# A change to a kernel

A Trainium2 kernel in Tile. Each change is traced through the code before it is run; then its result is given, and at the end why.

## The inputs

From the reference program:

~~~python
D_MODEL = 1024
BATCH = 1
SEQ = 256
DEPTH = 1
PLE_DIM = 256
MIX_WIDTH = D_MODEL
GDN_WIDTH = MIX_WIDTH // 2
HGRN_WIDTH = MIX_WIDTH - GDN_WIDTH
HEAD_DIM = 128
GDN_HEADS = GDN_WIDTH // HEAD_DIM
HGRN_HEADS = HGRN_WIDTH // HEAD_DIM
CONV_WIDTH = 4
GDN_CHUNK = 64
HGRN_CHUNK = 16
D_FF = 4 * D_MODEL
EPS = 1e-6
OFF_GDN_QKV = 0
OFF_GDN_Z = OFF_GDN_QKV + 3 * GDN_WIDTH
OFF_GDN_A = OFF_GDN_Z + GDN_WIDTH
OFF_GDN_B = OFF_GDN_A + GDN_HEADS
OFF_HG_F = OFF_GDN_B + GDN_HEADS
OFF_HG_I = OFF_HG_F + HGRN_WIDTH
OFF_HG_Q = OFF_HG_I + HGRN_WIDTH
OFF_HG_G = OFF_HG_Q + HGRN_WIDTH
IN_COLS = OFF_HG_G + HGRN_WIDTH
N_META = 16
D_MIX = D_MODEL
D_SC = D_MIX // 2
D_CF = D_MIX - D_SC
N_GROUPS_SC = 8
N_GROUPS_CF = 8
SC_WIDTH = 3
CF_WIDTH = 31
D_IN = 3 * D_SC + 2 * D_CF
PEER_HEADS = 8
PEER_N_KEYS = 128
PEER_N_EXPERTS = PEER_N_KEYS * PEER_N_KEYS
PEER_D_KEY = 256
PEER_D_HALF = PEER_D_KEY // 2
PEER_TOPK = 16
PEER_CHUNK = 256
_drawn_inputs = setup_inputs
def setup_inputs(seed=0):
    out = dict(first_inputs(seed))
    for name, value in second_inputs(seed + 1).items():
        if name != "x":
            out[name + "_2"] = value
    return out
def setup_inputs(seed=0):
    import zlib
    import numpy as np
    out = dict(_drawn_inputs(seed))
    spreads = {}
    factors = {'gdn_a_log': 3.465,
     'gdn_dt_bias': 7.044,
     'gdn_norm': 3.982,
     'hgrn_norm': 3.323,
     'post_mix_norm': 2.894,
     'pre_mlp_norm': 3.158,
     'post_mlp_norm': 9.367,
     'ple_norm': 17.365,
     'norm_mix_g_2': 3.244,
     'cf_conv_b_2': 10.276,
     'cf_ln_g_2': 26.144,
     'cf_ln_b_2': 25.012,
     'out_norm_g_sc_2': 29.18,
     'out_norm_g_cf_2': 25.795,
     'norm_ffn_g_2': 19.804,
     'final_norm_g_2': 8.018}
    for name, (base, spread) in spreads.items():
        noise = np.random.default_rng([zlib.crc32(name.encode()), seed]).standard_normal(out[name].shape)
        drawn = base * np.exp(spread * noise) if base else spread * noise
        out[name] = __import__('jax').numpy.asarray(drawn.astype(out[name].dtype))
    for name, factor in factors.items():
        out[name] = (out[name] * factor).astype(out[name].dtype)
    return out
~~~

## The kernel

This version passes the check below. Parts that the changes do not touch are left out, as marked.

~~~python
from contextlib import ExitStack
import concourse.bass as bass
import concourse.tile as tile
from concourse import mybir
from concourse._compat import with_exitstack
import concourse._compat as _compat
def _warn_once_fixed(msg, *args, **kwargs):
    pass
_compat.warn_once_per_call_stack = _warn_once_fixed
_compat.log.warn_once_per_call_stack = _warn_once_fixed
FT = mybir.dt.float32
FR = mybir.dt.float32r
BF = mybir.dt.bfloat16
I32 = mybir.dt.int32
U32 = mybir.dt.uint32
U16 = mybir.dt.uint16
AF = mybir.ActivationFunctionType
OP = mybir.AluOpType
AX = mybir.AxisListType
P = 128
T = 256
D = 1024
KT = D // P
EPS = 1e-6
NEG = -3.0e38
N_META = 16
TM = T + N_META
DBG = None
MARK = None
PRI = dict(mix=20000, tail=20000)
OPT = dict(lo="VVG", olo="V", mlo="V", gb=12, vdve=4, ring1=4, ring2=2, wq1=5, c31=(), stag=3, clo="G")
@with_exitstack
def body(ctx: ExitStack, tc: tile.TileContext, A, out):
    nc = tc.nc
    V, S, G, PE = nc.vector, nc.scalar, nc.gpsimd, nc.tensor
    def dbg(name, t, view=lambda o: o):
        if DBG is not None and name in DBG:
            nc.sync.dma_start(view(DBG[name]), t)
    def mark(label):
        if MARK is not None:
            MARK.append((nc.next_id(), label))
    def pool(cx, name, bufs=1, side="left"):
        return cx.enter_context(tc.tile_pool(name=name, bufs=bufs, side=side, reuse_waits="tile"))
    def psum(cx, name, bufs, side="left"):
        return cx.enter_context(tc.tile_pool(name=name, bufs=bufs, side=side, space=bass.MemoryType.PSUM))
    def bc(ap, n):
        return bass.AP(tensor=ap.tensor, offset=ap.offset, ap=[[0, P], [1, n]])
    consts = pool(ctx, "consts")
    resid = pool(ctx, "resid")
    small = pool(ctx, "small", 4)
    scratch = pool(ctx, "scratch", 2)
    wctx = ctx.enter_context(ExitStack())
    rings, turn = [], []
    def open_ring(cx, bufs):
        rings.append((pool(cx, "wraw", bufs, "right"), pool(cx, "wsplit", bufs, "right")))
        turn.extend([len(rings) - 1] * bufs)
    open_ring(wctx, OPT["ring1"])
    pmm = psum(ctx, "pmm", 4)
    mixps = ctx.enter_context(ExitStack())
# ... lines 60 to 62 left out
    for c in range(2):
        t = resid.tile([P, D], FT, name=f"h{c}")
        h.append(t)
    ident = consts.tile([P, P], FT, name="ident")
    upper = consts.tile([P, P], FT, name="upper")
    negm = consts.tile([P, P], FT, name="negm")
    lev = consts.tile([P, 8, P], BF, name="lev")
    ones = consts.tile([P, 1], FT, name="ones")
    mean512 = consts.tile([P, P], FT, name="mean512")
    mhalf = consts.tile([P, 8], FT, name="mhalf")
    cols = [consts.tile([P, P], FT, name=f"cols{i}") for i in range(3)]
    iota16 = consts.tile([P, 16], FT, name="iota16")
    adt = consts.tile([P, 8], FT, name="adt")
    gnorm = consts.tile([P, P], FT, name="gnorm")
    hnorm = consts.tile([P, P], FT, name="hnorm")
    ji = consts.tile([P, P], I32, name="ji")
    at = {}
    def mm(shape=(P, 512)):
        return pmm.tile(list(shape), FT, name="mm", tag="mm")
    def columns(i, part, q=nc.scalar):
        rows = scratch.tile([P, P], FT, name="rows", tag="jk")
        V.memset(rows, 0.0)
        r = 0
        for name, n in part:
            a = A[name]
            q.dma_start(rows[r:r + n, :], bass.AP(tensor=a.tensor, offset=a.offset, ap=[[P, n], [1, P]]))
            at[name] = (i, r)
            r += n
        pt = mm()
        PE.transpose(pt[:, :P], rows, ident)
        V.tensor_copy(cols[i], pt[:, :P])
    def col(name, i, n=1):
        b, r0 = at[name]
        return cols[b][:, r0 + i:r0 + i + n]
    with tc.high_priority(offset=50000):
        G.iota(ji, pattern=[[1, P]], base=0, channel_multiplier=-1)
        V.tensor_scalar(ident, ji, 0.0, None, op0=OP.is_equal)
# ... lines 100 to 105 left out
    def more_constants():
# ... lines 107 to 114 left out
        V.tensor_scalar(upper, ji, 0.0, None, op0=OP.is_ge)
        V.tensor_scalar(negm, upper, 1.0, 1.0e30, op0=OP.subtract, op1=OP.mult)
        tmp = scratch.tile([P, 5, P], I32, name="levt", tag="jk")
        strict, xf = tmp[:, 3, :].bitcast(FT), tmp[:, 4, :].bitcast(FT)
        V.tensor_scalar(strict, ji, 0.0, None, op0=OP.is_gt)
# ... lines 120 to 128 left out
        V.memset(mean512, 1.0 / 512)
        G.iota(iota16, pattern=[[1, 16]], base=0, channel_multiplier=0, allow_small_or_imprecise_dtypes=True)
    def gain(pl, name, tag, n=D):
        t = pl.tile([P, n], FT, name="gain", tag=tag)
        nc.sync.dma_start(t, bc(A[name], n))
        return t
    nlo = [0]
    def load_w(w, c0, n, kt=KT, k0=0, pat=None):
        raw, split = rings[turn[nlo[0] % len(turn)]]
        t = raw.tile([P, kt, n], FT, name="w", tag="w")
        nc.sync.dma_start(t, w.rearrange("(k p) n -> p k n", p=P)[:, k0:k0 + kt, c0:c0 + n])
        hi = split.tile([P, kt, n], FR, name="wh", tag="wh")
        S.copy(hi, t)
        lo = split.tile([P, kt, n], FR, name="wl", tag="wl")
        pat = pat or OPT["lo"]
        on_v = pat[nlo[0] % len(pat)] == "V"
        nlo[0] += 1
        if on_v:
            V.tensor_tensor(lo, t, hi.bitcast(FT), op=OP.subtract)
        else:
            for i in range(2):
                s_ = (slice(None), slice(i * kt // 2, (i + 1) * kt // 2)) if kt > 1 else (slice(None), 0, slice(i * n // 2, (i + 1) * n // 2))
                G.tensor_tensor(lo[s_], t[s_], hi[s_].bitcast(FT), op=OP.subtract)
        return hi, lo
    def mm3(ps, a, b, start, stop):
        for i, (x, y) in enumerate(((a[0], b[0]), (a[0], b[1]), (a[1], b[0]))):
            PE.matmul(ps, x, y, start=start and i == 0, stop=stop and i == 2)
    def rsqrt_of(ss, n, scale, np_=P):
        t = small.tile([P, n], FT, name="rs", tag=f"rs{n}")
        r_ = small.tile([P, n], FT, name="rr", tag=f"rr{n}")
        with tc.high_priority(offset=300000):
            G.tensor_scalar(t[:np_], ss[:np_], scale, EPS, op0=OP.mult, op1=OP.add)
            G.tensor_tensor(r_[:np_], t[:np_], mhalf[:np_, :n], op=OP.pow)
        return r_
    def row_rstd(x, n=D, np_=P):
        return sum_rstd([x[:, k:k + 512] for k in range(0, n, 512)], n, np_)
    def sum_rstd(parts, n=D, np_=P):
        ss = small.tile([P, 2], FT, name="ss", tag="ss")
        for i, x in enumerate(parts):
            jk = scratch.tile([P, 512], FT, name="jk", tag="sq")
            S.activation(jk[:np_], x, AF.Square, accum_out=ss[:np_, i:i + 1])
        with tc.high_priority(offset=300000):
            G.tensor_tensor(ss[:np_, 0:1], ss[:np_, 0:1], ss[:np_, 1:2], op=OP.add)
        return rsqrt_of(ss[:, 0:1], 1, 1.0 / n, np_)
    def head_rstd(x, scale):
        sq = scratch.tile([P, P], FT, name="sq", tag="sq")
        ss = small.tile([P, 4], FT, name="ss4")
        for b in range(4):
            S.activation(sq, x[:, b, :], AF.Square, accum_out=ss[:, b:b + 1])
        return rsqrt_of(ss, 4, scale)
    def transpose_in(dst, x, n, g=None, np_=P, c0=0, k_=0, alloc=None, start=0):
        hi, lo = dst
        for k0 in range(start, n, 4):
            m = min(4, n - k0)
# ... lines 183 to 195 left out
    def norm_T(dst, x, gname, np_=P, c0=0):
        r_ = row_rstd(x[:np_], np_=np_)
        xs = scratch.tile([P, D], FT, name="xs", tag="jk")
        V.tensor_scalar(xs[:np_], x[:np_], r_[:np_], None, op0=OP.mult)
        transpose_in(dst, xs, KT, g=col(gname, 0, 8), np_=np_, c0=c0)
    def pair(pl, shape, name, tag):
        return [pl.tile(shape, FR, name=f"{name}{i}", tag=f"{tag}{i}") for i in "hl"]
    def nat_part(ps, x, w, c0, k0, kn, first, last, by_tile=False, pat=None):
        steps = []
        for j in range(k0, k0 + kn, 2):
            wt = load_w(w, c0, 512, kt=2, k0=j, pat=pat)
            steps.append((wt, j))
        order = [(c, s_) for c in range(2) for s_ in steps] if by_tile else [(c, s_) for s_ in steps for c in range(2)]
        for c, (wt, j) in order:
            for k in range(j, j + 2):
                mm3(ps[c], [a[:, k, c * P:(c + 1) * P] for a in x], [a[:, k - j, :] for a in wt],
                    first and k == k0, last and k == k0 + kn - 1)
    def nat512(x, w, c0, by_tile=False, pat=None):
        ps = [mm() for c in range(2)]
        nat_part(ps, x, w, c0, 0, KT, True, True, by_tile, pat)
        return ps
    def trans_blocks(x, w, c0, nb, t0, n, evac, pat=None):
        for b0 in range(0, nb, 2):
            if n <= T:
                ps = mm((P, 2, T))
                outs = [ps[:, b, :n] for b in range(2)]
            else:
                outs = [mm()[:, :n] for b in range(2)]
            wt = [load_w(w, c0 + b0 * P, 2 * P, kt=4, k0=k, pat=pat) for k in (0, 4)]
            for b in range(2):
                for k in range(KT):
                    mm3(outs[b], [a[:, k % 4, b * P:(b + 1) * P] for a in wt[k // 4]], [a[:, k, t0:t0 + n] for a in x],
                        k == 0, k == KT - 1)
            evac(b0, ps[:, :, :n] if n <= T else outs)
    def post_norm_add(y, c, gt):
        yg = scratch.tile([P, 2, 512], FT, name="yg", tag="jk")
        for n in range(2):
            V.tensor_tensor(yg[:, n, :], y[n], gt[:, n * 512:(n + 1) * 512], op=OP.mult)
        r_ = sum_rstd(y)
        for n in range(2):
            ns = slice(n * 512, (n + 1) * 512)
            V.scalar_tensor_tensor(h[c][:, ns], yg[:, n, :], r_, h[c][:, ns], op0=OP.mult, op1=OP.add)
    def over_free(r_, np_=P, c0=0, ps=None):
        PE.matmul(ps[:, c0:c0 + np_], r_[:np_].to_broadcast([np_, P]), ident[:np_, :np_], start=True, stop=True)
    def head4(ap, n=P):
        return ap[:, :, None].to_broadcast([P, 4, n])
    def over(ap, n=4):
        return ap[:, None, :].to_broadcast([P, n, P])
    xp = pool(ctx, "xT", 1)
    def rows_(c):
        return slice(c * P, (c + 1) * P)
    mark("in")
    mixctx = ctx.enter_context(ExitStack())
    ain = pool(mixctx, "ain", 2)
    aout = pool(mixctx, "aout")
    xT = pair(xp, [P, KT, TM], "xT", "xT")
    r1, r1B = [], aout.tile([P, T], FT, name="r1B")
    for k in (0, 4):
        for c in range(2):
            transpose_in(xT, h[c], k + 4, g=col("pre_mix_norm", 0, 8), c0=c * P, start=k)
    for c in range(2):
        r_ = row_rstd(h[c])
        rk = consts.tile([P, 1], FT, name=f"r1{c}")
        G.tensor_copy(rk, r_)
        r1.append(rk)
    ps_ = mm()
    for c in range(2):
        over_free(r1[c], c0=c * P, ps=ps_)
    V.tensor_copy(r1B, ps_[:, :T])
    def over2(ap):
        return ap[:, None, :].to_broadcast([P, 2, T])
    w_in = A["w_in"][0]
    fT = aout.tile([P, 4, T], FT, name="fT")
    qT = aout.tile([P, 4, T], FT, name="qT")
    cv = aout.tile([P, 3, 4, T], FT, name="cv")
    z = [aout.tile([P, 512], FT, name=f"z{c}") for c in range(2)]
    ab = [aout.tile([P, 8], FT, name=f"ab{c}") for c in range(2)]
    iN = [aout.tile([P, 512], FT, name=f"iN{c}") for c in range(2)]
    gN = [aout.tile([P, 512], FT, name=f"gN{c}") for c in range(2)]
    def proj_f():
        trans_blocks(xT, w_in, 2056, 4, 0, T,
                     lambda b0, ps: V.tensor_tensor(fT[:, b0:b0 + 2, :], ps, over2(r1B), op=OP.mult))
    def proj_q():
        def ev(b0, ps):
            V.tensor_tensor(qT[:, b0:b0 + 2, :], ps, over2(r1B), op=OP.mult)
            S.activation(qT[:, b0:b0 + 2, :], qT[:, b0:b0 + 2, :], AF.Silu)
        trans_blocks(xT, w_in, 3080, 4, 0, T, ev)
    def conv(b0, ps):
        q = ain.tile([P, 2, T + 3], FT, name="qkvT")
        V.memset(q[:, :, 0:3], 0.0)
        V.tensor_tensor(q[:, :, 3:], ps, over2(r1B), op=OP.mult)
        for b in range(2):
            blk = b0 + b
            y = cv[:, blk // 4, blk % 4, :]
            S.activation(y, q[:, b, 0:T], AF.Copy, scale=col("gdn_conv", blk))
            for k in range(1, 4):
                V.scalar_tensor_tensor(y, q[:, b, k:k + T], col("gdn_conv", k * 12 + blk), y, op0=OP.mult, op1=OP.add)
        if b0 % 4 == 2:
            S.activation(cv[:, b0 // 4], cv[:, b0 // 4], AF.Silu)
    def proj_z(i):
        ps = [mm() for c in range(2)]
        for k0 in range(0, KT, 4):
# ... lines 298 to 308 left out
    def proj_i():
        for c, ps in enumerate(nat512(xT, w_in, 2568)):
            S.activation(iN[c], ps, AF.Copy, scale=r1[c])
    def proj_g():
        for c, ps in enumerate(nat512(xT, w_in, 3592)):
            S.activation(gN[c], ps, AF.Copy, scale=r1[c])
    mp = pool(mixctx, "mp")
    def g4(name="g"):
        return pg.tile([P, 4, P], FT, name=name, tag="g")
    def t4(name, c, pl=mp, tag=None):
        return pl.tile([P, 4, P], FT, name=f"{name}{c}", tag=f"{tag or name}{c}")
    C = range(2)
    H4 = range(4)
    def gdn():
        mark("gdn")
        ea = mp.tile([P, 4], FT, name="ea")
        S.activation(ea, adt[:, 0:4], AF.Exp)
        beta, gdec, u = [], [], []
        for c in C:
            b_ = mp.tile([P, 4], FT, name=f"beta{c}")
# ... lines 329 to 332 left out
        for c in C:
            t = mp.tile([P, 4], FT, name=f"sp0{c}")
            V.tensor_add(t, ab[c][:, 0:4], adt[:, 4:8])
            u_ = mp.tile([P, 4], FT, name=f"sp1{c}")
# ... lines 337 to 339 left out
        for c in C:
# ... lines 341 to 343 left out
            g_ = mp.tile([P, 4], FT, name=f"gdec{c}")
# ... lines 345 to 364 left out
        for c in C:
# ... lines 366 to 378 left out
            gc[c] = mp.tile([P, 4], FT, name=f"gc{c}")
# ... lines 380 to 429 left out
        S1 = mp.tile([P, 4, P], FT, name="S1", tag="nm0")
        for c in C:
# ... lines 432 to 437 left out
            else:
                eg = mp.tile([P, 4], FT, name="eg")
# ... lines 440 to 465 left out
            if c == 0:
                kt = mp.tile([P, 4], FT, name="kt")
# ... lines 468 to 475 left out
    def hgrn():
        mark("hgrn")
        lb = mp.tile([P, 4], FT, name="lb")
        olb = mp.tile([P, 4], FT, name="olb")
        lr = mp.tile([P, 4], FT, name="lr")
# ... lines 481 to 487 left out
        def t8(name, tag=None):
            return mp.tile([P, 4, T], FT, name=name, tag=tag or name)
        def by8(t):
            return t.rearrange("p h (c t) -> p (h c) t", c=2)
        kT, ca, cc, X_, W_ = [t8(n) for n in ("kT", "ca", "cc", "Xh", "Wh")]
        S.activation(X_, fT, AF.Abs)
        S.activation(X_, X_, AF.Exp, scale=-1.0)
        V.tensor_scalar(W_, fT, -1.0, 80.0, op0=OP.mult, op1=OP.min)
        S.activation(W_, W_, AF.Exp)
        V.tensor_tensor(W_, W_, head4(lb, T), op=OP.mult)
        S.activation(X_, X_, AF.Ln, bias=1.0)
        V.scalar_tensor_tensor(ca, fT, 0.0, X_, op0=OP.min, op1=OP.subtract)
        V.scalar_tensor_tensor(kT, fT, 0.0, X_, op0=OP.max, op1=OP.add)
        S.activation(kT, kT, AF.Exp, scale=-1.0)
        V.tensor_tensor(kT, kT, head4(olb, T), op=OP.mult)
        S.activation(X_, W_, AF.Ln, bias=1.0)
        V.tensor_add(ca, ca, X_)
        V.memset(cc, 0.0)
        att = mp.tile([P, 4, 2, P], FT, name="att", tag="fa")
        def sl(t, b, c):
            return t[:, b, c * P:(c + 1) * P]
        for c in C:
            pa = ph.tile([P, 4, P], FT, name="pa", tag="pa")
# ... lines 511 to 513 left out
        for l in range(7):
            s = 1 << l
            def halves(t):
                v_ = t.rearrange("p h (n two s) -> p (h n) two s", two=2, s=s)
                return v_[:, :, 0, :], v_[:, :, 1, :]
# ... lines 519 to 526 left out
            def right(t):
                return t.rearrange("p h (n two s) -> p h n two s", two=2, s=s)[:, :, :, 1, :]
            for c in C:
                pa = ph.tile([P, 4, P], FT, name="pa", tag="pa")
# ... lines 531 to 540 left out
    def hgrn_end(att, ca, cc, X_, W_, kT, sl):
# ... lines 542 to 545 left out
        pt = ph.tile([P, 4, P], FT, name="pa", tag="pa")
        for b in H4:
            PE.transpose(pt[:, b, :], sl(W_, b, 0), ident)
        ksn = mp.tile([P, 4, P], FT, name="ksn", tag="ca")
        S.copy(ksn, pt)
        p1 = ph.tile([P, 4, P], FT, name="pa", tag="pa")
        for b in H4:
            PE.matmul(p1[:, b, :], ksn[:, b, :], iN[0][:, b * P:(b + 1) * P], start=True, stop=True)
        S1h = mp.tile([P, 4, P], FT, name="S1h", tag="kT")
        S.copy(S1h, p1)
        os_ = []
        for c in C:
            po = ph.tile([P, 4, P], FT, name="pa", tag="pa")
# ... lines 559 to 562 left out
            o = mp.tile([P, 4, P], FT, name=f"ob{c}", tag=("cc", "Xh")[c])
# ... lines 564 to 588 left out
        st = hgrn()
# ... lines 590 to 605 left out
    with ExitStack() as mx:
# ... lines 607 to 612 left out
        steps = [(n, j, load_w(A["w_out"][0], n * 512, 512, kt=2, k0=j, pat=OPT["olo"])) for n in range(2) for j in (0, 2)]
# ... lines 614 to 618 left out
        r2B = mp1.tile([P, T], FT, name="r2B")
# ... lines 620 to 625 left out
        pT = [mp2.tile([P, 2, T], FR, name=f"p{i}", tag=i) for i in ("relu", "usq")]
        for c in C:
            pn = scratch.tile([P, 2 * P], FT, name="pn", tag="jk")
            nc.sync.dma_start(pn, A["p"][0, 0, rows_(c), :])
            transpose_in(pT, pn, 2, c0=c * P)
        wt = [load_w(A["w_ple_proj"][0], 0, D, kt=1, k0=k, pat=OPT["mlo"]) for k in range(2)]
        e = [mp1.tile([P, D], FT, name=f"e{c}", tag=f"e{c}") for c in C]
# ... lines 633 to 643 left out
        def relu2(uT, b0, ps):
# ... lines 645 to 650 left out
            r_ = mp2.tile([P, 2, T], FT, name="relu")
            V.scalar_tensor_tensor(r_, ps, 0.0, over2(r2B), op0=OP.max, op1=OP.mult)
            u_ = mp2.tile([P, 2, T], FT, name="usq")
# ... lines 654 to 657 left out
        acc = [pacc.tile([P, 2, 512], FT, name=f"dn{c}") for c in C]
        Q = 8
        uTs = []
        def up(q):
            uT = pair(mp2, [P, Q, T], "uT", "uT")
            uTs.append(uT)
            trans_blocks(xT, A["w_mlp_up"][0], q * Q * P, Q, 0, T, lambda b0, ps: relu2(uT, b0, ps), pat=OPT["mlo"])
        def down(q):
            def one(c, kk, wt):
                for n in range(2):
                    mm3(acc[c][:, n, :], [a[:, kk - q * Q, rows_(c)] for a in uTs[q]],
                        [a[:, 0, n * 512:(n + 1) * 512] for a in wt], kk == 0, kk == 31)
# ... lines 670 to 688 left out
        for c in C:
            post_norm_add([acc[c][:, n, :] for n in range(2)], c, gt)
            dbg("h2", h[c], lambda o: o[rows_(c)])
            transpose_in(xT, h[c], KT, c0=c * P)
        mark("gate")
        for n in range(2):
            ns = slice(n * 512, (n + 1) * 512)
            for c, ps in enumerate(nat512(xT, A["w_ple_gate"][0], n * 512, by_tile=n == 1, pat=OPT["mlo"])):
                sg = mp2.tile([P, 512], FT, name="sg", tag="relu")
                S.activation(sg, ps, AF.Sigmoid)
                V.tensor_mul(sg, sg, e[c][:, ns])
                V.tensor_add(h[c][:, ns], h[c][:, ns], sg)
        for c in C:
            dbg("h3", h[c], lambda o: o[rows_(c)])
    mlpps.close()
    mark("conv")
    wqp = pool(ctx, "wqp")
    wq = []
    def load_wq(pl, hd):
        t = pl.tile([P, KT, 2 * P], FT, name=f"wq{hd}")
        nc.sync.dma_start(t, A["peer_w_q_2"][0].rearrange("(k p) n -> p k n", p=P)[:, :, hd * 256:(hd + 1) * 256])
        wq.append(t)
    with ExitStack() as mx:
        mp1 = pool(mx, "cv")
        pcv = psum(mx, "pcv", 2, "right")
        pst = psum(mx, "pst", 1, "right")
        st, sums = pst.tile([P, 4, P], FT, name="st"), pst.tile([P, 8], FT, name="sums")
        skT = wqp.tile([P, 16, P], FT, name="skT")
        src = A["peer_sub_keys_2"][0].rearrange("h s n d -> n (h s) d")
        for i in range(4):
            sk = scratch.tile([P, 4, P], FT, name="sk", tag="jk")
            nc.sync.dma_start(sk, src[:, i * 4:(i + 1) * 4, :])
            pt = mm((P, 4, P))
            for k in range(4):
                PE.transpose(pt[:, k, :], sk[:, k, :], ident)
            S.copy(skT[:, i * 4:(i + 1) * 4, :], pt)
        M = N_META
        x2 = pair(xq, [P, KT, TM], "x2", "xT")
        mt = scratch.tile([P, D], FT, name="mt", tag="jk")
        nc.sync.dma_start(mt[:M], A["meta_tokens_2"])
        norm_T(x2, mt, "norm_mix_g_2", np_=M, c0=0)
        for c in C:
            norm_T(x2, h[c], "norm_mix_g_2", c0=M + c * P)
        w2 = A["w_in_2"][0]
        uc = mp1.tile([P, 4, 14 + TM], FT, name="uc")
        V.memset(uc[:, :, :14], 0.0)
        sg = mp1.tile([P, 4, TM], FT, name="sgg")
        def sgate(b0, ps):
            for i in range(2):
                S.activation(sg[:, b0 + i, :], ps[i], AF.Sigmoid)
        cf = mp1.tile([P, 4, T], FT, name="cf")
        def gated(b0, ps):
            for i in range(2):
                V.tensor_tensor(uc[:, b0 + i, 14:], ps[i], sg[:, b0 + i, :], op=OP.mult)
# ... lines 743 to 745 left out
        junk = small.tile([P, 1], FT, name="junk")
        S.activation(junk, sg[:, 3, 0:1], AF.Silu)
        xv = mp1.tile([P, 4, 2 + T], FT, name="xv")
        xm = mp1.tile([P, 4, TM], FT, name="xm", tag="sgg")
        def exv(b0, ps):
            for i in range(2):
                S.copy(xm[:, b0 + i, :], ps[i])
        trans_blocks(x2, w2, 0, 4, 0, TM, exv, pat=OPT["clo"])
        def cxv(b0, ps):
            for i in range(2):
                V.tensor_tensor(xv[:, b0 + i, :], ps[i][:, M - 2:], xm[:, b0 + i, M - 2:], op=OP.mult)
        trans_blocks(x2, w2, 1024, 4, 0, TM, cxv, pat=OPT["clo"])
        sc = mp1.tile([P, 4, T], FT, name="sc")
        def conv3(b0, ps):
            for i in range(2):
                b = b0 + i
                S.activation(sc[:, b, :], xv[:, b, 0:T], AF.Copy, scale=col("sc_conv_w_2", b))
                for k in range(1, 3):
                    V.scalar_tensor_tensor(sc[:, b, :], xv[:, b, k:k + T], col("sc_conv_w_2", k * 4 + b),
                                           sc[:, b, :], op0=OP.mult, op1=OP.add)
            V.tensor_tensor(sc[:, b0:b0 + 2, :], ps, sc[:, b0:b0 + 2, :], op=OP.mult)
        trans_blocks(x2, w2, 512, 4, M, T, conv3, pat=OPT["clo"])
        mark("cvend")
        y2 = pair(xp, [P, KT, TM], "y2", "xT")
        def token_rstd(src, c, i):
            sq = mp1.tile([P, 4, P], FT, name="sqc", tag=f"sqc{c}")
            S.activation(sq, src, AF.Square)
            for b in H4:
                PE.matmul(sums[:, i + c:i + c + 1], sq[:, b, :], ones, start=b == 0, stop=b == 3)
            ss = small.tile([P, 1], FT, name="ssc", tag="ssc")
            V.tensor_copy(ss, sums[:, i + c:i + c + 1])
            return rsqrt_of(ss, 1, 1.0 / 512)
        def scaled(i, src, c, blocks=range(4)):
            gn = ("out_norm_g_sc_2", "out_norm_g_cf_2")[i]
            for b in blocks:
                k, s_ = i * 4 + b, src[:, b, :]
                S.activation(y2[0][:, k, rows_(c)], s_, AF.Copy, scale=col(gn, b))
                V.scalar_tensor_tensor(y2[1][:, k, rows_(c)], s_, col(gn, b), y2[0][:, k, rows_(c)].bitcast(FT),
                                       op0=OP.mult, op1=OP.subtract)
        w_o2 = A["w_out_2"][0]
        for c in C:
            scaled(0, sc[:, :, rows_(c)], c)
        rsc = [token_rstd(sc[:, :, rows_(c)], c, 0) for c in C]
        for n in range(2):
            ns = slice(n * 512, (n + 1) * 512)
            ps = [pcv.tile([P, 512], FT, name="o2", tag="o2") for c in C] if n == 0 else [mm() for c in C]
            nat_part(ps, y2, w_o2, n * 512, 0, 4, True, True, pat=OPT["clo"])
            for c in C:
                t = scratch.tile([P, 512], FT, name="half", tag="jk")
                S.activation(t, ps[c], AF.Copy, scale=rsc[c])
                G.tensor_tensor(h[c][:, ns], h[c][:, ns], t, op=OP.add)
        for k in range(31):
            for b in H4:
                wk_ = col("cf_conv_w_2", k * 4 + b)
                if k == 0:
                    V.tensor_scalar(cf[:, b, :], uc[:, b, 0:T], wk_, col("cf_conv_b_2", b), op0=OP.mult, op1=OP.add)
                else:
                    V.scalar_tensor_tensor(cf[:, b, :], uc[:, b, k:k + T], wk_, cf[:, b, :], op0=OP.mult, op1=OP.add)
        steps = [(n, j, load_w(w_o2, n * 512, 512, kt=2, k0=j, pat=OPT["clo"])) for n in range(2) for j in (4, 6)]
        for hd in range(OPT["wq1"]):
            load_wq(wqp, hd)
        cfs = mp1.tile([P, 2, 4, P], FT, name="cfs", tag="xv")
        cfc = [cfs[:, c] for c in C]
        for c in C:
            for b in H4:
                PE.matmul(st[:, c, :], mean512, cf[:, b, rows_(c)], start=b == 0, stop=b == 3)
            V.tensor_tensor(cfc[c], cf[:, :, rows_(c)], over(st[:, c, :]), op=OP.subtract)
        rl = [token_rstd(cfc[c], c, 2) for c in C]
        for c in C:
            over_free(rl[c], c0=0, ps=st[:, 2 + c, :])
        for c in C:
            V.tensor_tensor(cfc[c], cfc[c], over(st[:, 2 + c, :]), op=OP.mult)
            for b in H4:
                S.activation(cfc[c][:, b, :], cfc[c][:, b, :], AF.Silu, scale=col("cf_ln_g_2", b),
                             bias=col("cf_ln_b_2", b))
                scaled(1, cfc[c], c, [b])
        rcf = [token_rstd(cfc[c], c, 4) for c in C]
        hT = [xq.tile([P, KT, P], FT, name=f"hT{c}", tag="xT" + "hl"[c]) for c in C]
        def bottom(c, n, ps):
            for m, j, wt in steps:
                if m == n:
                    for k in range(j, j + 2):
                        mm3(ps, [a[:, k, rows_(c)] for a in y2], [a[:, k - j, :] for a in wt], k == 4, k == 7)
        def finish(c, n, ps):
            ns = slice(n * 512, (n + 1) * 512)
            V.scalar_tensor_tensor(h[c][:, ns], ps, rcf[c], h[c][:, ns], op0=OP.mult, op1=OP.add)
            pt = mm((P, 4, P))
            for k in range(4):
                last = PE.transpose(pt[:, k, :], h[c][:, (n * 4 + k) * P:(n * 4 + k + 1) * P], ident)
            for k in range(4):
                kk = n * 4 + k
                gk = col("norm_ffn_g_2", kk)
                if k % 2:
                    S.activation(hT[c][:, kk, :], pt[:, k, :], AF.Copy, scale=gk)
                else:
                    V.tensor_scalar(hT[c][:, kk, :], pt[:, k, :], gk, None, op0=OP.mult)
            return last.ins
        ps = [[pcv.tile([P, 512], FT, name="o2", tag="o2") for n in range(2)], [mm() for n in range(2)]]
        r4 = []
        bottom(0, 0, ps[0][0])
        bottom(0, 1, ps[0][1])
        bottom(1, 0, ps[1][0])
        i0 = finish(0, 0, ps[0][0])
        i1 = finish(0, 1, ps[0][1])
        with tc.issue_after(i1):
            bottom(1, 1, ps[1][1])
            for n in range(2):
                finish(1, n, ps[1][n])
        for c in C:
            r_ = row_rstd(h[c])
            rk = consts.tile([P, 1], FT, name=f"r4{c}")
            G.tensor_copy(rk, r_)
            r4.append(rk)
            dbg("h4", h[c], lambda o: o[rows_(c)])
    wctx.close()
    mark("hn")
    wqp2 = pool(ctx, "wqp2")
    for hd in range(OPT["wq1"], 8):
        load_wq(wqp2, hd)
    pr = pool(ctx, "peer")
    gb = pool(ctx, "gb", OPT["gb"])
    hn = [pr.tile([P, D], FT, name=f"hn{c}") for c in C]
    for c in C:
        nc.sync.dma_start(hn[c], bc(A["norm_ffn_g_2"], D))
    idx = [pr.tile([P, P], I32, name=f"idx{c}") for c in C]
    gates = [pr.tile([P, 8, 16], FT, name=f"gates{c}") for c in C]
    act = [pr.tile([P, P], FT, name=f"act{c}") for c in C]
    rt2 = pool(ctx, "rt2", 2)
    wk = pool(ctx, "wk", 1)
    pva = psum(ctx, "pva", 1, "right")
    def queries(c, hd):
        qh = rt2.tile([P, 2, P], FT, name="qh")
        ps = mm((P, 2, P))
        for b in range(2):
            for k in range(KT):
                PE.matmul(ps[:, b, :], wq[hd][:, k, b * P:(b + 1) * P], hT[c][:, k, :], start=k == 0, stop=k == KT - 1)
        S.copy(qh, ps)
        return qh
    def route(c, hd, qh):
        mark("route%d.%d" % (c, hd))
        ps = mm()
        sc = rt2.tile([P, 2, P], FT, name="scores")
        for s in range(2):
            PE.matmul(ps[:, s * P:(s + 1) * P], qh[:, s, :], skT[:, hd * 2 + s, :], start=True, stop=True)
        S.activation(sc, ps[:, :2 * P].rearrange("p (s n) -> p s n", s=2), AF.Copy, scale=r4[c])
        v16 = rt2.tile([P, 2, 16], FT, name="v16")
        i16 = rt2.tile([P, 2, 16], U32, name="i16")
        def top16(v_, i_, x_):
            V.max(v_[:, 0:8], x_)
            V.max_index(i_[:, 0:8], v_[:, 0:8], x_)
            V.match_replace(x_, v_[:, 0:8], x_, NEG)
            V.max(v_[:, 8:16], x_)
            V.max_index(i_[:, 8:16], v_[:, 8:16], x_)
        for s in range(2):
            top16(v16[:, s, :], i16[:, s, :], sc[:, s, :])
        cand = rt2.tile([P, 16, 16], FT, name="cand")
        V.tensor_tensor(cand, v16[:, 0, :][:, :, None].to_broadcast([P, 16, 16]),
                        v16[:, 1, :][:, None, :].to_broadcast([P, 16, 16]), op=OP.add)
        vals = rt2.tile([P, 16], FT, name="vals")
        pos = rt2.tile([P, 16], U32, name="pos")
        top16(vals, pos, cand.rearrange("p a b -> p (a b)"))
        sel = []
        for s in range(2):
            pi = rt2.tile([P, 16], U32, name="pi")
            if s == 0:
                V.tensor_single_scalar(pi, pos, 4, op=OP.logical_shift_right)
            else:
                V.tensor_single_scalar(pi, pos, 15, op=OP.bitwise_and)
            pf = rt2.tile([P, 16], FT, name="pf")
            V.tensor_copy(pf, pi)
            ef = rt2.tile([P, 16], FT, name="ef")
            V.tensor_copy(ef, i16[:, s, :])
            eq = rt2.tile([P, 16, 16], FT, name="eq")
            V.tensor_tensor(eq, pf[:, :, None].to_broadcast([P, 16, 16]),
                            iota16[:, None, :].to_broadcast([P, 16, 16]), op=OP.is_equal)
            V.tensor_tensor(eq, eq, ef[:, None, :].to_broadcast([P, 16, 16]), op=OP.mult)
            es = rt2.tile([P, 16], FT, name=f"es{s}")
            V.tensor_reduce(es, eq, axis=AX.X, op=OP.add)
            sel.append(es)
        done = V.scalar_tensor_tensor(idx[c][:, hd * 16:(hd + 1) * 16], sel[0], 128.0, sel[1], op0=OP.mult, op1=OP.add)
        gt_ = gates[c][:, hd, :]
        V.tensor_scalar(gt_, vals, vals[:, 0:1], None, op0=OP.subtract)
        sm = rt2.tile([P, 1], FT, name="sm")
        S.activation(gt_, gt_, AF.Exp, accum_out=sm)
        V.reciprocal(sm, sm)
        V.tensor_scalar(gt_, gt_, sm, None, op0=OP.mult)
        return done.ins
    def on_vector(k):
        return k % OPT["vdve"] == 1 if OPT["vdve"] else False
    def gather(table, c, s):
        rw = gb.tile([P, D], FT, name="rw")
        G.indirect_dma_start(out=rw, out_offset=None, in_=A[table][0],
                             in_offset=bass.IndirectOffsetOnAxis(ap=idx[c][:, s:s + 1], axis=0))
        return rw
    def experts(c, hd):
        mark("exp%d.%d" % (c, hd))
        hs = slice(hd * 16, hd * 16 + 16)
        for s in range(hd * 16, hd * 16 + 16):
            rw = gather("peer_u_2", c, s)
            V.tensor_tensor_reduce(rw, rw, hn[c], 1.0, 0.0, OP.mult, OP.add, accum_out=act[c][:, s:s + 1])
        wg = wk.tile([P, 16], FT, name="wg", bufs=2)
        S.activation(wg, act[c][:, hs], AF.Gelu_apprx_tanh)
        V.tensor_mul(wg, wg, gates[c][:, hd, :])
        for k in range(16):
            s = hd * 16 + k
            rw = gather("peer_v_2", c, s)
            if on_vector(k):
                V.scalar_tensor_tensor(h[c], rw, wg[:, k:k + 1], h[c], op0=OP.mult, op1=OP.add)
            else:
                dg = wk.tile([P, P], FT, name="dg", bufs=3)
                S.activation(dg, ident, AF.Copy, scale=wg[:, k:k + 1])
                first = all(on_vector(j % 16) for j in range(s))
                last = all(on_vector(j % 16) for j in range(s + 1, P))
                for n in range(2):
                    ns = slice(n * 512, (n + 1) * 512)
                    PE.matmul(acc[c][:, ns], dg, rw[:, ns], start=first, stop=last)
    acc = [pva.tile([P, D], FT, name=f"vacc{c}") for c in C]
    routed = None
    for hd in range(8):
        for c in C:
            with ExitStack() as after:
                if routed is not None:
                    after.enter_context(tc.issue_after(routed))
                routed = route(c, hd, queries(c, hd))
            if hd == 0:
                V.scalar_tensor_tensor(hn[c], h[c], r4[c], hn[c], op0=OP.mult, op1=OP.mult)
                dbg("hn4", hn[c], lambda o: o[rows_(c)])
            experts(c, hd)
    mark("end")
    for c in C:
        dbg("idx", idx[c], lambda o: o[rows_(c)])
        dbg("gates", gates[c], lambda o: o[rows_(c)].rearrange("p (h k) -> p h k", h=8))
        for n in range(2):
            ns = slice(n * 512, (n + 1) * 512)
            V.tensor_tensor(h[c][:, ns], acc[c][:, ns], h[c][:, ns], op=OP.add)
        dbg("h5", h[c], lambda o: o[rows_(c)])
        nc.sync.dma_start(hn[c], bc(A["final_norm_g_2"], D))
        r_ = row_rstd(h[c])
        V.scalar_tensor_tensor(h[c], h[c], r_, hn[c], op0=OP.mult, op1=OP.mult)
        nc.sync.dma_start(out[0, rows_(c), :], h[c])
_INS = ["x", "p", "pre_mix_norm", "w_in", "gdn_conv", "gdn_a_log", "gdn_dt_bias", "gdn_norm", "hgrn_lb_logits",
        "hgrn_norm", "w_out", "post_mix_norm", "pre_mlp_norm", "w_mlp_up", "w_mlp_down", "post_mlp_norm",
        "w_ple_proj", "ple_norm", "w_ple_gate", "meta_tokens_2", "norm_mix_g_2", "w_in_2", "sc_conv_w_2",
        "cf_conv_w_2", "cf_conv_b_2", "cf_ln_g_2", "cf_ln_b_2", "out_norm_g_sc_2", "out_norm_g_cf_2", "w_out_2",
        "norm_ffn_g_2", "peer_w_q_2", "peer_sub_keys_2", "peer_u_2", "peer_v_2", "final_norm_g_2"]
def kernel(**inputs):
    import numpy as np
# ... lines 993 to 996 left out
    for name in _INS:
        a = np.ascontiguousarray(inputs[name])
        arrays[f"in_{name}_dram"] = a
        args[name] = nc.dram_tensor(f"in_{name}_dram", a.shape, mybir.dt.from_np(a.dtype), kind="ExternalInput").ap()
    out = nc.dram_tensor("out_0_dram", (1, T, D), FT, kind="ExternalOutput").ap()
# ... lines 1002 to 1006 left out
~~~

## The check

Each version is built for the chip and then run in the instruction-level simulator with its race detector on. The run must end, and the outputs must be finite and agree with the reference within bounds. A version can fail by a data race, a semaphore race, a deadlock, NaN or inf, wrong values, a read of memory that it has not written, or a refusal by the build. The simulator fills memory that was never written with NaN and refuses most reads of bytes that still belong to an earlier tile. Tile gives a tile its slot at its first write; tiles of one tag take their slots in the order in which the code first writes them, while other ready work may be reordered; a deadlock over slots is found when the kernel is built. The race detector takes semaphore waits and drains, with what follows from them, as order. Queue order serves between TensorE's matmuls and transposes, except in the row-tile case below; on another engine it does not order a compute instruction's write after an earlier compute instruction's read, whatever the distance. It also counts as data races, when nothing orders them, two engines on one PSUM bank and 32-partition quadrant, reads included; two matmuls from different row tiles of one tiling mode into one bank and quadrant; and two Pool instructions in which different Q7 cores both read or both write the same 16 partitions, the cores being counted from each operand's start partition. A wait on an engine's compute instruction covers its earlier compute instructions. Most reads of SBUF or PSUM bytes last written under another tensor's name are refused, padding included.

## Change 1, to the kernel above

~~~diff
--- before.py
+++ after.py
@@ -28,7 +28,7 @@
 DBG = None
 MARK = None
 PRI = dict(mix=20000, tail=20000)
-OPT = dict(lo="VVG", olo="V", mlo="V", gb=12, vdve=4, ring1=4, ring2=2, wq1=5, c31=(), stag=3, clo="G")
+OPT = dict(lo="VVG", olo="V", mlo="V", gb=12, vdve=4, ring1=4, ring2=2, wq1=4, c31=(), stag=3, clo="G")
 @with_exitstack
 def body(ctx: ExitStack, tc: tile.TileContext, A, out):
     nc = tc.nc
@@ -152,7 +152,8 @@
         return hi, lo
     def mm3(ps, a, b, start, stop):
         for i, (x, y) in enumerate(((a[0], b[0]), (a[0], b[1]), (a[1], b[0]))):
-            PE.matmul(ps, x, y, start=start and i == 0, stop=stop and i == 2)
+            r = PE.matmul(ps, x, y, start=start and i == 0, stop=stop and i == 2)
+        return r
     def rsqrt_of(ss, n, scale, np_=P):
         t = small.tile([P, n], FT, name="rs", tag=f"rs{n}")
         r_ = small.tile([P, n], FT, name="rr", tag=f"rr{n}")
@@ -236,7 +237,7 @@
             ns = slice(n * 512, (n + 1) * 512)
             V.scalar_tensor_tensor(h[c][:, ns], yg[:, n, :], r_, h[c][:, ns], op0=OP.mult, op1=OP.add)
     def over_free(r_, np_=P, c0=0, ps=None):
-        PE.matmul(ps[:, c0:c0 + np_], r_[:np_].to_broadcast([np_, P]), ident[:np_, :np_], start=True, stop=True)
+        return PE.matmul(ps[:, c0:c0 + np_], r_[:np_].to_broadcast([np_, P]), ident[:np_, :np_], start=True, stop=True)
     def head4(ap, n=P):
         return ap[:, :, None].to_broadcast([P, 4, n])
     def over(ap, n=4):
@@ -713,15 +714,6 @@
         pcv = psum(mx, "pcv", 2, "right")
         pst = psum(mx, "pst", 1, "right")
         st, sums = pst.tile([P, 4, P], FT, name="st"), pst.tile([P, 8], FT, name="sums")
-        skT = wqp.tile([P, 16, P], FT, name="skT")
-        src = A["peer_sub_keys_2"][0].rearrange("h s n d -> n (h s) d")
-        for i in range(4):
-            sk = scratch.tile([P, 4, P], FT, name="sk", tag="jk")
-            nc.sync.dma_start(sk, src[:, i * 4:(i + 1) * 4, :])
-            pt = mm((P, 4, P))
-            for k in range(4):
-                PE.transpose(pt[:, k, :], sk[:, k, :], ident)
-            S.copy(skT[:, i * 4:(i + 1) * 4, :], pt)
         M = N_META
         x2 = pair(xq, [P, KT, TM], "x2", "xT")
         mt = scratch.tile([P, D], FT, name="mt", tag="jk")
@@ -767,11 +759,12 @@
         trans_blocks(x2, w2, 512, 4, M, T, conv3, pat=OPT["clo"])
         mark("cvend")
         y2 = pair(xp, [P, KT, TM], "y2", "xT")
+        summed = {}
         def token_rstd(src, c, i):
             sq = mp1.tile([P, 4, P], FT, name="sqc", tag=f"sqc{c}")
             S.activation(sq, src, AF.Square)
             for b in H4:
-                PE.matmul(sums[:, i + c:i + c + 1], sq[:, b, :], ones, start=b == 0, stop=b == 3)
+                summed[i + c] = PE.matmul(sums[:, i + c:i + c + 1], sq[:, b, :], ones, start=b == 0, stop=b == 3).ins
             ss = small.tile([P, 1], FT, name="ssc", tag="ssc")
             V.tensor_copy(ss, sums[:, i + c:i + c + 1])
             return rsqrt_of(ss, 1, 1.0 / 512)
@@ -786,14 +779,26 @@
         for c in C:
             scaled(0, sc[:, :, rows_(c)], c)
         rsc = [token_rstd(sc[:, :, rows_(c)], c, 0) for c in C]
-        for n in range(2):
+        OUT2 = ((1, 0), (1, 2), (0, 4), (0, 6), (1, 4), (1, 6))
+        def product(n, c, j, ps):
+            wt = [w for m, i, w in steps if (m, i) == (n, j)][0]
+            for k in range(j, j + 2):
+                last = mm3(ps, [a[:, k, rows_(c)] for a in y2], [a[:, k - j, :] for a in wt], k % 4 == 0, k % 4 == 3)
+            return last.ins
+        def top(n, ps):
+            nat_part(ps, y2, w_o2, n * 512, 0, 4, True, True, pat=OPT["clo"])
+        def add_top(n, ps):
             ns = slice(n * 512, (n + 1) * 512)
-            ps = [pcv.tile([P, 512], FT, name="o2", tag="o2") for c in C] if n == 0 else [mm() for c in C]
-            nat_part(ps, y2, w_o2, n * 512, 0, 4, True, True, pat=OPT["clo"])
             for c in C:
-                t = scratch.tile([P, 512], FT, name="half", tag="jk")
-                S.activation(t, ps[c], AF.Copy, scale=rsc[c])
-                G.tensor_tensor(h[c][:, ns], h[c][:, ns], t, op=OP.add)
+                V.scalar_tensor_tensor(h[c][:, ns], ps[c], rsc[c], h[c][:, ns], op0=OP.mult, op1=OP.add)
+        tops = [[pcv.tile([P, 512], FT, name="o2", tag="o2") for c in C], [mm() for c in C]]
+        top(0, tops[0])
+        sk = []
+        for i in range(2):
+            t = scratch.tile([P, 8, P], FT, name="sk", tag="jk")
+            nc.sync.dma_start(t, A["peer_sub_keys_2"][0].rearrange("h s n d -> n (h s) d")[:, i * 8:(i + 1) * 8, :])
+            sk.append(t)
+        steps = [(n, j, load_w(w_o2, n * 512, 512, kt=2, k0=j, pat=OPT["clo"])) for n, j in OUT2]
         for k in range(31):
             for b in H4:
                 wk_ = col("cf_conv_w_2", k * 4 + b)
@@ -801,31 +806,42 @@
                     V.tensor_scalar(cf[:, b, :], uc[:, b, 0:T], wk_, col("cf_conv_b_2", b), op0=OP.mult, op1=OP.add)
                 else:
                     V.scalar_tensor_tensor(cf[:, b, :], uc[:, b, k:k + T], wk_, cf[:, b, :], op0=OP.mult, op1=OP.add)
-        steps = [(n, j, load_w(w_o2, n * 512, 512, kt=2, k0=j, pat=OPT["clo"])) for n in range(2) for j in (4, 6)]
         for hd in range(OPT["wq1"]):
             load_wq(wqp, hd)
         cfs = mp1.tile([P, 2, 4, P], FT, name="cfs", tag="xv")
         cfc = [cfs[:, c] for c in C]
         for c in C:
             for b in H4:
-                PE.matmul(st[:, c, :], mean512, cf[:, b, rows_(c)], start=b == 0, stop=b == 3)
-            V.tensor_tensor(cfc[c], cf[:, :, rows_(c)], over(st[:, c, :]), op=OP.subtract)
-        rl = [token_rstd(cfc[c], c, 2) for c in C]
-        for c in C:
-            over_free(rl[c], c0=0, ps=st[:, 2 + c, :])
+                mean = PE.matmul(st[:, c, :], mean512, cf[:, b, rows_(c)], start=b == 0, stop=b == 3)
+            sub = V.tensor_tensor(cfc[c], cf[:, :, rows_(c)], over(st[:, c, :]), op=OP.subtract)
+        with tc.issue_after(mean.ins):
+            product(1, 0, 0, tops[1][0])
+            at_ = product(1, 0, 2, tops[1][0])
+        with tc.issue_after(at_):
+            rl = [token_rstd(cfc[c], c, 2) for c in C]
+        with tc.issue_after(summed[3]):
+            product(1, 1, 0, tops[1][1])
+            at_ = product(1, 1, 2, tops[1][1])
+        with tc.issue_after(sub.ins):
+            for n in range(2):
+                add_top(n, tops[n])
+        with tc.issue_after(at_):
+            for c in C:
+                at_ = over_free(rl[c], c0=0, ps=st[:, 2 + c, :])
         for c in C:
             V.tensor_tensor(cfc[c], cfc[c], over(st[:, 2 + c, :]), op=OP.mult)
             for b in H4:
                 S.activation(cfc[c][:, b, :], cfc[c][:, b, :], AF.Silu, scale=col("cf_ln_g_2", b),
                              bias=col("cf_ln_b_2", b))
                 scaled(1, cfc[c], c, [b])
-        rcf = [token_rstd(cfc[c], c, 4) for c in C]
+        skT = wqp.tile([P, 16, P], FT, name="skT")
+        with tc.issue_after(at_.ins):
+            for i in range(4):
+                pt = mm((P, 4, P))
+                for k in range(4):
+                    at_ = PE.transpose(pt[:, k, :], sk[i // 2][:, i % 2 * 4 + k, :], ident)
+                V.tensor_copy(skT[:, i * 4:(i + 1) * 4, :], pt)
         hT = [xq.tile([P, KT, P], FT, name=f"hT{c}", tag="xT" + "hl"[c]) for c in C]
-        def bottom(c, n, ps):
-            for m, j, wt in steps:
-                if m == n:
-                    for k in range(j, j + 2):
-                        mm3(ps, [a[:, k, rows_(c)] for a in y2], [a[:, k - j, :] for a in wt], k == 4, k == 7)
         def finish(c, n, ps):
             ns = slice(n * 512, (n + 1) * 512)
             V.scalar_tensor_tensor(h[c][:, ns], ps, rcf[c], h[c][:, ns], op0=OP.mult, op1=OP.add)
@@ -840,15 +856,55 @@
                 else:
                     V.tensor_scalar(hT[c][:, kk, :], pt[:, k, :], gk, None, op0=OP.mult)
             return last.ins
+        def ask(c, hd, ps, k0):
+            for b in range(2):
+                for k in range(k0, k0 + 4):
+                    last = PE.matmul(ps[b], wq[hd][:, k, b * P:(b + 1) * P], hT[c][:, k, :],
+                                     start=k == 0, stop=k == KT - 1)
+            return last.ins
+        def queries(c, hd, pl):
+            qh = pl.tile([P, 2, P], FT, name="qh")
+            ps = mm((P, 2, P))
+            for b in range(2):
+                for k in range(KT):
+                    PE.matmul(ps[:, b, :], wq[hd][:, k, b * P:(b + 1) * P], hT[c][:, k, :], start=k == 0, stop=k == KT - 1)
+            S.copy(qh, ps)
+            return qh
         ps = [[pcv.tile([P, 512], FT, name="o2", tag="o2") for n in range(2)], [mm() for n in range(2)]]
-        r4 = []
-        bottom(0, 0, ps[0][0])
-        bottom(0, 1, ps[0][1])
-        bottom(1, 0, ps[1][0])
-        i0 = finish(0, 0, ps[0][0])
-        i1 = finish(0, 1, ps[0][1])
-        with tc.issue_after(i1):
-            bottom(1, 1, ps[1][1])
+        rcf, r4 = [], []
+        with tc.issue_after(at_.ins):
+            product(0, 0, 4, ps[0][0])
+            at_ = product(0, 0, 6, ps[0][0])
+        with tc.issue_after(at_):
+            rcf.append(token_rstd(cfc[0], 0, 4))
+        with tc.issue_after(summed[4]):
+            product(1, 0, 4, ps[0][1])
+            at_ = product(1, 0, 6, ps[0][1])
+        with tc.issue_after(at_):
+            at_ = finish(0, 0, ps[0][0])
+        with tc.issue_after(at_):
+            product(0, 1, 4, ps[1][0])
+            at_ = product(0, 1, 6, ps[1][0])
+        with tc.issue_after(at_):
+            at_ = finish(0, 1, ps[0][1])
+        qh0 = wqp.tile([P, 2, P], FT, name="qh0")
+        qp = [pst.tile([P, P], FT, name="qp", tag="st"), mm((P, P))]
+        with tc.issue_after(at_):
+            at_ = ask(0, 0, qp, 0)
+        with tc.issue_after(at_):
+            rcf.append(token_rstd(cfc[1], 1, 4))
+        with tc.issue_after(summed[5]):
+            at_ = ask(0, 0, qp, 4)
+        for b in range(2):
+            S.copy(qh0[:, b, :], qp[b])
+        with tc.issue_after(at_):
+            at_ = product(1, 1, 4, ps[1][1])
+        sp = pst.tile([P, 2, P], FT, name="sp", tag="st")
+        with tc.issue_after(at_):
+            for s_ in range(2):
+                at_ = PE.matmul(sp[:, s_, :], qh0[:, s_, :], skT[:, s_, :], start=True, stop=True)
+        with tc.issue_after(at_.ins):
+            product(1, 1, 6, ps[1][1])
             for n in range(2):
                 finish(1, n, ps[1][n])
         for c in C:
@@ -857,6 +913,8 @@
             G.tensor_copy(rk, r_)
             r4.append(rk)
             dbg("h4", h[c], lambda o: o[rows_(c)])
+        sc0 = wqp.tile([P, 2, P], FT, name="sc0")
+        S.activation(sc0, sp, AF.Copy, scale=r4[0])
     wctx.close()
     mark("hn")
     wqp2 = pool(ctx, "wqp2")
@@ -873,21 +931,15 @@
     rt2 = pool(ctx, "rt2", 2)
     wk = pool(ctx, "wk", 1)
     pva = psum(ctx, "pva", 1, "right")
-    def queries(c, hd):
-        qh = rt2.tile([P, 2, P], FT, name="qh")
-        ps = mm((P, 2, P))
-        for b in range(2):
-            for k in range(KT):
-                PE.matmul(ps[:, b, :], wq[hd][:, k, b * P:(b + 1) * P], hT[c][:, k, :], start=k == 0, stop=k == KT - 1)
-        S.copy(qh, ps)
-        return qh
-    def route(c, hd, qh):
-        mark("route%d.%d" % (c, hd))
+    def scores(c, hd, qh):
         ps = mm()
         sc = rt2.tile([P, 2, P], FT, name="scores")
         for s in range(2):
             PE.matmul(ps[:, s * P:(s + 1) * P], qh[:, s, :], skT[:, hd * 2 + s, :], start=True, stop=True)
         S.activation(sc, ps[:, :2 * P].rearrange("p (s n) -> p s n", s=2), AF.Copy, scale=r4[c])
+        return sc
+    def route(c, hd, sc):
+        mark("route%d.%d" % (c, hd))
         v16 = rt2.tile([P, 2, 16], FT, name="v16")
         i16 = rt2.tile([P, 2, 16], U32, name="i16")
         def top16(v_, i_, x_):
@@ -923,12 +975,13 @@
             V.tensor_reduce(es, eq, axis=AX.X, op=OP.add)
             sel.append(es)
         done = V.scalar_tensor_tensor(idx[c][:, hd * 16:(hd + 1) * 16], sel[0], 128.0, sel[1], op0=OP.mult, op1=OP.add)
-        gt_ = gates[c][:, hd, :]
-        V.tensor_scalar(gt_, vals, vals[:, 0:1], None, op0=OP.subtract)
-        sm = rt2.tile([P, 1], FT, name="sm")
-        S.activation(gt_, gt_, AF.Exp, accum_out=sm)
-        V.reciprocal(sm, sm)
-        V.tensor_scalar(gt_, gt_, sm, None, op0=OP.mult)
+        with tc.issue_after(done.ins):
+            gt_ = gates[c][:, hd, :]
+            V.tensor_scalar(gt_, vals, vals[:, 0:1], None, op0=OP.subtract)
+            sm = rt2.tile([P, 1], FT, name="sm")
+            S.activation(gt_, gt_, AF.Exp, accum_out=sm)
+            V.reciprocal(sm, sm)
+            V.tensor_scalar(gt_, gt_, sm, None, op0=OP.mult)
         return done.ins
     def on_vector(k):
         return k % OPT["vdve"] == 1 if OPT["vdve"] else False
@@ -963,12 +1016,14 @@
     routed = None
     for hd in range(8):
         for c in C:
+            sc = sc0 if (c, hd) == (0, 0) else scores(c, hd, queries(c, hd, rt2))
             with ExitStack() as after:
                 if routed is not None:
                     after.enter_context(tc.issue_after(routed))
-                routed = route(c, hd, queries(c, hd))
+                routed = route(c, hd, sc)
             if hd == 0:
-                V.scalar_tensor_tensor(hn[c], h[c], r4[c], hn[c], op0=OP.mult, op1=OP.mult)
+                with tc.issue_after(routed):
+                    V.scalar_tensor_tensor(hn[c], h[c], r4[c], hn[c], op0=OP.mult, op1=OP.mult)
                 dbg("hn4", hn[c], lambda o: o[rows_(c)])
             experts(c, hd)
     mark("end")
~~~

### Trace

1. Hunks in diff order.
 - `wq1=4`: four `wq` tiles go to `wqp`, four to `wqp2`.
 - `mm3` and `over_free` return their matmul.
 - The early `skT` block goes, with its four `jk` tiles, `mm` tiles and ScalarE copies.
 - `token_rstd` records its last matmul in `summed[i + c]`.
 - `OUT2`, `product`, `top`, `add_top`: `w_out_2` products are split. The `h` add moves from GpSimd to VectorE, and two `sk` tiles take `jk`.
 - The six `steps` loads stand ahead of the 31-tap convolution.
 - Mean, statistics, top products and `over_free` are chained by `issue_after`. `skT` is built later with VectorE copies.
 - `ask`, `queries`, `qh0`, `qp`, `sp`, `sc0`: head 0 of tile 0 is scored early. `qp[0]` and `sp` use PSUM tag `st`.
 - `scores` is split from `route`; gate code and the `hn` product gain NoSync edges.

2. Does space hold? Conv phase per partition, from printed tiles:
 - consts 7456, `resid` 8192, `small` 1024, `scratch` 2*(4096+2048)=12288, `xp` 17408, `xq` 17408 (taken as its own pool). Base: 63776.
 - Pool `cv`: `uc` 4576, `sgg` 4352, `cf` 4096, `xv` 4128, `sc` 4096, `sqc0/1` 4096, giving 25344.
 - Six ring slots at 12288 give 73728.
 - Old `wqp` 49152: total 212000. New `wqp` is 32768+8192+1024+1024=43008: total 205856.
 The Trainium skill's SBUF page gives about 208 KiB usable. The old total fits with about 830 to spare, which limits what unprinted tiles can add to this base.

3. The final phase grows, so it is added too: 63776 + `wqp` 43008 + `wqp2` 32768 + `peer` 11264 + `gb` 49152 + `rt2` 2*4832=9664 + `wk` 1664 = 211296. Even with about 830 unseen bytes this is about 212,100, below about 212,800. Narrow, but it fits. The `xq` declaration is left out, so this rests on that reading.

4. Can six held weights starve a ring? `turn` is filled by `turn.extend([len(rings) - 1] * bufs)`. With 4+2 slots, six successive loads use each slot once, and the two loads of `top(0)` are consumed before. Suppose only four slots were open: load (1,4) would wait for (1,0), freed by `product(1, 1, 0, ...)`, which does not need (1,4); (1,6) likewise waits for (1,2). `OUT2` is in consumption order, so no cycle appears in either case.

5. Are `product` indices right? For j=0, k is 0,1 with start at 0; j=2 gives k 2,3 with stop at 3. For j=4, k%4==0 starts at 4; j=6 stops at 7. The weight index `k - j` is 0 or 1 in a `kt=2` tile. Calls pass (n, c): `product(1, 0, 4, ps[0][1])` is n=1, c=0, and `ps` is indexed [c][n]. Matches `finish(0, 1, ps[0][1])`.

6. Do the two `sk` tiles block anyone? [P,8,P] fp32 is 4096 bytes, the size of `xs` under `jk`. They hold both slots until the `skT` transposes. Between them, `token_rstd` uses `mp1`, `add_top` uses no scratch, and the removed `half` tile was the other `jk` user. `row_rstd` uses `sq`. No waiter. Index: i=1 reads `sk[0][:, 4+k]`, i=2 reads `sk[1][:, k]`; DRAM rows 0..7 and 8..15. Each lands in `skT` row i*4+k.

7. PSUM banks: `pmm` 4, `pcv` 2, `pst` two tags, 8 in all. First writes of `mm`: `tops[1][0]`, `tops[1][1]`, four `skT` tiles, `finish(0,0)`, `ps[1][0]`, `finish(0,1)`, `qp[1]`, `ps[1][1]`, `finish(1,0)`, `finish(1,1)`. The `tops[1]` slots are freed by `add_top(1)`. It needs `product(1, 1, 2)`, which follows `summed[3]`, fed by ScalarE squares of `cfc[1]`, fed by `sub`. Nothing there needs a VectorE instruction after `sub`. Later, `ps[1][0]`, `qp[1]`, `ps[1][1]` and one transpose tile make four; `qp[1]` is freed by the `qh0` copy.

8. Tag `o2`: `ps[0][0]` waits for `tops[0][0]`, read by `add_top(0)`, which waits on `rsc` and `top(0)`, both earlier. Tag `st`: `qp[0]` waits for the VectorE reads of `st[:, 2 + c, :]`. `sp` waits for `S.copy(qh0[:, b, :], qp[b])`, and those copies wait for `ask(0, 0, qp, 4)`, which precedes `sp` on TensorE. No cycle.

9. Do open groups lose bits? `ask(..., 0)` leaves `qp[0]` and `qp[1]` open while `token_rstd` starts a group in `sums`. The Trainium skill's PSUM page says `first_mm` clears its bank over the written quadrants. `sums`, `qp[0]` and `qp[1]` are in three banks. `ps[1][1]` stays open across the `sp` matmuls, again another bank. The two `sp` starts share a bank, but each is a complete single matmul, so clearing bits leaves its data.

10. Small tiles: `rr1` has four slots. Order is `rsc0, rsc1, rl0, rl1, rcf0, rcf1`, then the final norms. `rcf0` needs one of these slots released: `over_free`, the last reader of `rl0`, finishes before the `cfc[0]` that feeds `rcf0`. For `rcf1` the last reader of `rl1` has finished likewise. The final norms take slots already released, such as those last read by `over_free` or `add_top`. Closed.

11. Does the chain of NoSync edges contradict data order? `ask(0,0,qp,0)` reads `hT[0]` blocks 0..3 from `finish(0,0)`; the second half reads 4..7 from `finish(0,1)`. Both are earlier. `finish(0, ...)` needs `rcf[0]`, appended beforehand; `finish(1, ...)` needs `rcf[1]`. `at_` alternates between result and instruction: `over_free`, transpose and `sp` results are passed as `.ins`; `product`, `ask` and `finish` already return `.ins`. Types agree.

12. Operand legality and first writers: `add_top` on VectorE has one PSUM input, an SBUF input and a [P,1] scalar. Its reads follow the completed products through tracked dependencies. `qh0` is written for both b before both `sp` matmuls. `sc0` is fully written from `sp` before `route`, and `match_replace` alters each half of it once. It lives in `wqp`, which outlives the block. `pva` reuses the right banks after `sp` is read; tracked releases cover that.

13. Values: `sc0` equals r4[0] times qh·skT for head 0, the same scaling as `scores`. `skT[:, s_, :]` is `hd * 2 + s` at hd=0. `hn` is multiplied after `routed` but before `experts`, and the tracked write orders its readers. In `route`, the gate block's edge follows `done`, already traced.

14. `transpose_in` and the line opening `xq` are left out; neither is altered. The riskiest new access is `qp[0]`/`sp` in tag `st`, with groups open across other products; it closes through `S.copy(qh0[:, b, :], qp[b])` and separate banks. The tight final-phase space is the remaining doubt. The forecast is that the version builds and agrees with the reference.

Verdict before the run: it passes the check (chance of passing: 80 in 100).

### Result

The version passed the check.

## Why change 1 passed

A near version read memory that it had not written, or went out of bounds:

~~~text
RuntimeError: Attempt to read data for psum tensor mm_5197 (id: 183) accessed memory that's potentially conflicting with
  - mm_4468 (line 81, id: 161)
  - mm_4946 (line 81, id: 177)
~~~

From that version to this one:

~~~diff
--- before.py
+++ after.py
@@ -818,7 +818,4 @@
             product(1, 0, 0, tops[1][0])
             at_ = product(1, 0, 2, tops[1][0])
-        with tc.issue_after(sub.ins):
-            for n in range(2):
-                add_top(n, tops[n])
         with tc.issue_after(at_):
             rl = [token_rstd(cfc[c], c, 2) for c in C]
@@ -826,4 +823,7 @@
             product(1, 1, 0, tops[1][1])
             at_ = product(1, 1, 2, tops[1][1])
+        with tc.issue_after(sub.ins):
+            for n in range(2):
+                add_top(n, tops[n])
         with tc.issue_after(at_):
             for c in C:
@@ -842,6 +842,4 @@
                     at_ = PE.transpose(pt[:, k, :], sk[i // 2][:, i % 2 * 4 + k, :], ident)
                 V.tensor_copy(skT[:, i * 4:(i + 1) * 4, :], pt)
-        for hd in range(OPT["wq1"]):
-            load_wq(wqp, hd)
         hT = [xq.tile([P, KT, P], FT, name=f"hT{c}", tag="xT" + "hl"[c]) for c in C]
         def finish(c, n, ps):
@@ -862,5 +860,5 @@
             for b in range(2):
                 for k in range(k0, k0 + 4):
-                    last = PE.matmul(ps[:, b, :], wq[hd][:, k, b * P:(b + 1) * P], hT[c][:, k, :],
+                    last = PE.matmul(ps[b], wq[hd][:, k, b * P:(b + 1) * P], hT[c][:, k, :],
                                      start=k == 0, stop=k == KT - 1)
             return last.ins
@@ -891,5 +889,5 @@
             at_ = finish(0, 1, ps[0][1])
         qh0 = wqp.tile([P, 2, P], FT, name="qh0")
-        qp = pst.tile([P, 2, P], FT, name="qp", tag="st")
+        qp = [pst.tile([P, P], FT, name="qp", tag="st"), mm((P, P))]
         with tc.issue_after(at_):
             at_ = ask(0, 0, qp, 0)
@@ -898,5 +896,6 @@
         with tc.issue_after(summed[5]):
             at_ = ask(0, 0, qp, 4)
-        S.copy(qh0, qp)
+        for b in range(2):
+            S.copy(qh0[:, b, :], qp[b])
         with tc.issue_after(at_):
             at_ = product(1, 1, 4, ps[1][1])
~~~

It holds because every PSUM tile is written, in code order, before it is read. The easiest place to break is `add_top(1, tops[1])`, which reads both `tops[1][0]` and `tops[1][1]`. `tops[1][1]` is only named by `mm()` when the list is built. Its first writer is `product(1, 1, 0, tops[1][1])`, completed by `product(1, 1, 2, tops[1][1])`. In this version both stand above the `add_top` loop, so the read gets a tracked dependency on finished sums.

The near version had that loop above `product(1, 1, ...)`. `tc.issue_after(sub.ins)` adds an edge to `sub` only and supplies no data. The VectorE read of `tops[1][1]` therefore came before any write. The refused psum tensor `mm_5197` is likely that tile, and `mm_4468` and `mm_4946` are likely earlier holders of those bytes; the message does not name the code variable. The deciding rule comes from the check: most reads of bytes last written under another tensor's name are refused.

The other exposed place is `ask`, which opens both groups and finishes them later. `qp` puts them in two tiles, hence two banks, so the `first_mm` of one cannot clear the other's bits, as the Trainium skill's PSUM page describes.

On a chip. No chip run of this version is shown, and a pass in the simulator leaves that open.

The trace in hindsight. Step 9 with step 8 closes the split query sums. Step 7 names the write that `add_top(1)` needs, but step 12 only says "Its reads follow the completed products through tracked dependencies"; no step asks whether the write precedes the read in the code, so the riskiest read is only partly closed. Step 7 is false in "Nothing there needs a VectorE instruction after `sub`": the tile-1 sums matmuls write the bank that `V.tensor_copy(ss, sums[:, i + c:i + c + 1])` of tile 0 reads, and that copy follows `sub`. It needs no `add_top`, so no cycle results. The sums 205856 and 211296 recount correctly. Steps 2 and 3 rested on the left-out `xq` line; the pass settles the space and deadlock doubts.

To carry over. When a change moves a consumer of PSUM tiles among split, `issue_after`-chained matmuls, check in code order that each tile it reads has had its own writes, since a NoSync edge to another instruction writes nothing.
